# Start-up loads of the second 128-row slice moved to the hardware DMA queues with on-chip bf16 conversion

A Trainium2 kernel in Tile, reviewed for correctness before it was run.

## The reference

~~~python
import numpy as np
def setup_inputs():
    batch, m, k, n = 16, 512, 1024, 768
    return {
        "input": np.random.randn(batch, m, k).astype(np.float32),
        "grad_output": np.random.randn(batch, m, n).astype(np.float32),
    }
def reference(input: np.ndarray, grad_output: np.ndarray) -> np.ndarray:
    grad_weight = np.einsum('bmk,bmn->kn', input, grad_output)
    return grad_weight.astype(np.float32)
import numpy as _np_drawn
_drawn = setup_inputs
def setup_inputs():
    _np_drawn.random.seed(62786533)
    return _drawn()
~~~

## The kernel before

This version passed the check below.

~~~python
from contextlib import ExitStack
import concourse.bass as bass
import concourse.tile as tile
from concourse import bass_utils, mybir
from concourse._compat import with_exitstack
P = 128
NA = 512
PHASES = [5, 7, 10, 15, 18, 9]
BANKWISE = [1, 1, 1, 1, 1, 9]
SPLIT = 2
PAIRED = 22
WARMUP = 33
@with_exitstack
def kernel_body(
    ctx: ExitStack,
    tc: tile.TileContext,
    input: bass.AP,
    grad_output: bass.AP,
    out: bass.AP,
):
    nc = tc.nc
    bf16 = mybir.dt.bfloat16
    f32 = mybir.dt.float32
    B, M, K = input.shape
    _, _, N = grad_output.shape
    S = B * M // P
    KS = K // P
    NB = N - NA
    assert sum(PHASES) == S
    X = input.rearrange("b m k -> (b m) k")
    G = grad_output.rearrange("b m n -> (b m) n")
    OUT = out.rearrange("(ks p) n -> p ks n", p=P)
    head = ctx.enter_context(tc.tile_pool(name="head", bufs=1))
    early = ctx.enter_context(tc.tile_pool(name="early", bufs=1))
    xg = ctx.enter_context(tc.tile_pool(name="xg", bufs=13))
    accp = ctx.enter_context(tc.tile_pool(name="accp", bufs=1))
    psum = ctx.enter_context(tc.tile_pool(name="psum", bufs=8, space=bass.MemoryType.PSUM))
    acc = accp.tile([P, KS, N], f32, name="acc")
    xblk = [None] * S
    gwide = [None] * S
    gnarrow = [None] * S
    QX = 256
    g0f = head.tile([P, NA], f32, name="g0f")
    x0f = head.tile([P, K], f32, name="x0f")
    nc.scalar.dma_start(out=x0f, in_=X[0:P, :])
    nc.sync.dma_start(out=g0f, in_=G[0:P, 0:NA])
    ones = nc.const_aps.tensor(1.0, (P, P), bf16)
    wps = psum.tile([P, NA], f32, name="bank")
    for i in range(WARMUP):
        nc.tensor.matmul(wps[:, 0:P], ones, ones, start=(i == 0), stop=(i == WARMUP - 1))
    g0 = head.tile([P, NA], bf16, name="g0")
    x0 = [head.tile([P, QX], bf16, name=f"x0_{i}") for i in range(4)]
    nc.vector.tensor_copy(out=g0, in_=g0f)
    for i in range(4):
        nc.scalar.copy(out=x0[i], in_=x0f[:, i * QX : (i + 1) * QX])
    xblk[0] = lambda k: x0[k // 2][:, (k % 2) * P : (k % 2 + 1) * P]
    gwide[0] = g0[:, :]
    def load_split(slices):
        n = len(slices)
        for s in slices:
            if s == 0:
                continue
            gt = early.tile([P, NA], bf16, name=f"gw{s}")
            xt = early.tile([P, K], bf16, name=f"x{s}")
            nc.gpsimd.dma_start(out=gt, in_=G[s * P : (s + 1) * P, 0:NA])
            nc.gpsimd.dma_start(out=xt, in_=X[s * P : (s + 1) * P, :])
            xblk[s] = lambda k, xt=xt: xt[:, k * P : (k + 1) * P]
            gwide[s] = gt[:, :]
        gn = early.tile([P, n, NB], bf16, name=f"gn{slices[0]}")
        rows = slice(slices[0] * P, (slices[0] + n) * P)
        nc.gpsimd.dma_start(out=gn, in_=G[rows, NA:N].rearrange("(s p) n -> p s n", p=P))
        for i, s in enumerate(slices):
            gnarrow[s] = gn[:, i, :]
    def load_rows(s, R):
        gt = xg.tile([P, R, N], bf16, name=f"gt{R}", bufs=10 if R == 1 else 14)
        xt = xg.tile([P, R, K], bf16, name=f"xt{R}", bufs=10 if R == 1 else 14)
        rows = slice(s * P, (s + R) * P)
        nc.gpsimd.dma_start(out=gt, in_=G[rows, :].rearrange("(p r) n -> p r n", r=R))
        nc.gpsimd.dma_start(out=xt, in_=X[rows, :].rearrange("(p r) k -> p r k", r=R))
        for r in range(R):
            xblk[s + r] = lambda k, xt=xt, r=r: xt[:, r, k * P : (k + 1) * P]
            gwide[s + r] = gt[:, r, 0:NA]
            gnarrow[s + r] = gt[:, r, NA:N]
    loaded = 0
    def load_phase(ph):
        nonlocal loaded
        if ph >= len(PHASES):
            return
        if ph < SPLIT:
            load_split(list(range(loaded, loaded + PHASES[ph])))
            loaded += PHASES[ph]
            return
        upto = sum(PHASES[: ph + 1])
        while loaded < upto:
            R = 2 if loaded >= PAIRED else 1
            load_rows(loaded, R)
            loaded += R
    evac_count = 0
    def evacuate(dst, src, first, last, k, c0, c1):
        nonlocal evac_count
        if first:
            if evac_count % 2 == 0:
                nc.vector.tensor_copy(out=dst, in_=src)
            else:
                nc.scalar.copy(out=dst, in_=src)
            evac_count += 1
        else:
            nc.vector.tensor_add(out=dst, in0=src, in1=dst)
        if last:
            nc.sync.dma_start(out=OUT[:, k, c0:c1], in_=dst)
    load_phase(0)
    s0 = 0
    for ph, C in enumerate(PHASES):
        first, last = ph == 0, ph == len(PHASES) - 1
        slices = list(range(s0, s0 + C))
        s0 += C
        load_phase(ph + 1)
        streamed = slices[: C - BANKWISE[ph]]
        rest = slices[C - BANKWISE[ph] :]
        if streamed:
            banks = [psum.tile([P, NA], f32, name="bank") for _ in range(KS)]
            for i, s in enumerate(streamed):
                for k in range(KS):
                    nc.tensor.matmul(
                        banks[k], xblk[s](k), gwide[s], start=(i == 0), stop=False
                    )
        for k in range(KS):
            bank = banks[k] if streamed else psum.tile([P, NA], f32, name="bank")
            for i, s in enumerate(rest):
                nc.tensor.matmul(
                    bank,
                    xblk[s](k),
                    gwide[s],
                    start=(i == 0 and not streamed),
                    stop=(i == len(rest) - 1),
                )
            evacuate(acc[:, k, 0:NA], bank, first, last, k, 0, NA)
        for k in range(KS):
            bank = psum.tile([P, NA], f32, name="bank")
            for i, s in enumerate(slices):
                nc.tensor.matmul(
                    bank[:, 0:NB],
                    xblk[s](k),
                    gnarrow[s],
                    start=(i == 0),
                    stop=(i == C - 1),
                )
            evacuate(acc[:, k, NA:N], bank[:, 0:NB], first, last, k, NA, N)
_INS = ['input', 'grad_output']
_OUTS = [((1024, 768), 'float32')]
def kernel(**inputs):
    import numpy as _np
    import concourse.bacc as _bacc
    import concourse.tile as _tile
    from concourse import mybir as _mybir
    from concourse.bass_utils import run_bass_kernel_spmd as _run
    nc = _bacc.Bacc("TRN2", target_bir_lowering=False, num_devices=1)
    arrays, args = {}, []
    for name in _INS:
        a = _np.ascontiguousarray(inputs[name])
        if a.dtype.kind in "iu":
            a = a.astype(_np.int64)
        arrays[f"in_{name}_dram"] = a
        args.append(nc.dram_tensor(f"in_{name}_dram", a.shape, _mybir.dt.from_np(a.dtype), kind="ExternalInput").ap())
    for i, (shape, dtype) in enumerate(_OUTS):
        dt = _mybir.dt.from_np(_np.dtype(dtype))
        args.append(nc.dram_tensor(f"out_{i}_dram", shape, dt, kind="ExternalOutput").ap())
    with _tile.TileContext(nc) as tc:
        kernel_body(tc, *args)
    r = _run(nc, [arrays], core_ids=[0])
    got = tuple(r.results[0][f"out_{i}_dram"] for i in range(len(_OUTS)))
    return got[0]
~~~

## The change

The kernel computes grad_weight as a sum over 64 row slices of 128 rows, and its first matmuls on these slices wait for the first loads. Slice 0 already arrives as fp32 over the sync and scalar queues and is converted on chip, while all other slices come through casting DMAs on the gpsimd queue. The change gives slice 1 the same treatment: `x1f` and `g1f` are loaded as fp32 over the two hardware queues and VectorE converts them into `x1` and `g1`. This takes two casting DMAs off the head of the gpsimd queue, so that the TensorEngine gets its second slice sooner and slice 2 moves forward.

~~~diff
--- before.py
+++ after.py
@@ -43,8 +43,12 @@
     g0f = head.tile([P, NA], f32, name="g0f")
     x0f = head.tile([P, K], f32, name="x0f")
     nc.scalar.dma_start(out=x0f, in_=X[0:P, :])
     nc.sync.dma_start(out=g0f, in_=G[0:P, 0:NA])
+    x1f = head.tile([P, K], f32, name="x1f")
+    g1f = head.tile([P, NA], f32, name="g1f")
+    nc.sync.dma_start(out=x1f, in_=X[P : 2 * P, :])
+    nc.scalar.dma_start(out=g1f, in_=G[P : 2 * P, 0:NA])
     ones = nc.const_aps.tensor(1.0, (P, P), bf16)
     wps = psum.tile([P, NA], f32, name="bank")
     for i in range(WARMUP):
         nc.tensor.matmul(wps[:, 0:P], ones, ones, start=(i == 0), stop=(i == WARMUP - 1))
@@ -54,12 +58,19 @@
     for i in range(4):
         nc.scalar.copy(out=x0[i], in_=x0f[:, i * QX : (i + 1) * QX])
     xblk[0] = lambda k: x0[k // 2][:, (k % 2) * P : (k % 2 + 1) * P]
     gwide[0] = g0[:, :]
+    g1 = head.tile([P, NA], bf16, name="g1")
+    x1 = [head.tile([P, NA], bf16, name=f"x1_{i}") for i in range(2)]
+    nc.vector.tensor_copy(out=g1, in_=g1f)
+    for i in range(2):
+        nc.vector.tensor_copy(out=x1[i], in_=x1f[:, i * NA : (i + 1) * NA])
+    xblk[1] = lambda k: x1[k // 4][:, (k % 4) * P : (k % 4 + 1) * P]
+    gwide[1] = g1[:, :]
     def load_split(slices):
         n = len(slices)
         for s in slices:
-            if s == 0:
+            if s < 2:
                 continue
             gt = early.tile([P, NA], bf16, name=f"gw{s}")
             xt = early.tile([P, K], bf16, name=f"x{s}")
             nc.gpsimd.dma_start(out=gt, in_=G[s * P : (s + 1) * P, 0:NA])
~~~

## The check

The check is the build for the chip, then a run in the instruction-level simulator with its race detector on. The run must end, and the outputs must be finite and agree with the reference within bounds. The ways it can end:

A. it passes
B. a data race: two accesses to the same memory (SBUF, PSUM or DRAM) that nothing orders, a PSUM bank conflict among them
C. a semaphore race: a wait that different increments can meet, or an increment or clear that is not ordered with a wait and can change what the wait sees
D. deadlock or hang: instructions wait on each other for ever, whether the build finds the cycle, the simulator stops, or the run times out
E. NaN or inf turns up in an output or on the way
F. wrong values: finite, but they differ from the reference by more than the check allows
G. a read of memory that was never written or still holds another tile's data, or an access out of bounds
H. the build refuses the kernel: no space, an operand or instruction that the hardware rules do not allow, or a check of the builder such as low-precision accumulation
I. the chip stops the program with an error

## The review, before the run

**SBUF space.** This is the first thing to count, because the change adds tiles to a kernel with deep buffers. All pools are entered on one `ExitStack` and stay open to the end of the body, so their sizes add up. Bytes per partition after the change:

- `head`, bufs=1: `g0f` 2048, `x0f` 4096, `x1f` 4096, `g1f` 2048, `g0` 1024, four `x0_i` at 512, `g1` 1024, two `x1_i` at 1024. The sum is 18432; it was 9216.
- `early`, bufs=1: slices 2 to 11 at 1024 + 2048 each give 30720. `gn0` takes 5·256·2 = 2560 and `gn5` takes 7·256·2 = 3584. The sum is 36864; it was 39936.
- `xg`: `gt1` 1536·10 = 15360, `xt1` 2048·10 = 20480, `gt2` 3072·14 = 43008, `xt2` 4096·14 = 57344. The sum is 136192. The per-tile `bufs=10 if R == 1 else 14` replaces the pool's 13.
- `accp`: 8·768·4 = 24576.

The total was 209920 bytes (205 KiB) and is now 216064 bytes (211 KiB). The Trainium skill's SBUF page gives 224 KiB active per partition on trn2, less 16 KiB of DMA-descriptor scratch, so about 208 KiB (212992 bytes) is usable. The old version had 3072 bytes to spare. The change adds 9216 in `head`, returns 3072 from `early`, and is 3072 bytes over.

Could some of that be reclaimed? The fp32 staging tiles are dead soon after start-up, but each has its own name in a bufs=1 pool that is never closed, so its slot stays reserved. The scratch cannot be given up either, because the casting loads are issued with `nc.gpsimd.dma_start` and need the descriptor rings. `gt2` and `xt2` have 21 tiles each, so all 14 slots are real. No line shrinks a buffer count to pay for the new tiles.

**PSUM.** The tag `bank` has 8 slots of one 2 KiB bank, all 8 banks. The change does not touch it. The warm-up bank is recycled as before.

**Indices and shapes.** `x1[k // 4][:, (k % 4) * P : ...]` with two 512-wide tiles covers k = 0..7 exactly. `x1f[:, i * NA : (i + 1) * NA]` covers 1024 columns. `X[P : 2 * P, :]` and `G[P : 2 * P, 0:NA]` are the rows of slice 1. These are safe.

**Coverage of slices.** `if s < 2: continue` skips only slices 0 and 1, and both have `xblk` and `gwide` set before `load_phase(0)`. `gnarrow[1]` still comes from `gn0`, whose rows start at slice 0 and span five slices. No read lacks a writer.

**Ordering.** DMA into `x1f`/`g1f`, the VectorE copies and the matmuls are all accesses to pool tiles, so Tile derives the waits. There are no hand-written semaphores. Two queues now carry two fp32 loads each, into distinct tiles.

**Slots and deadlock.** The new tiles are each written once, with unique names, and wait for no release. The `xg` rotation is unchanged.

**dtypes and numerics.** The sync and scalar DMAs are fp32 to fp32, so no cast falls on a hardware queue. Conversion to bf16 is by `nc.vector.tensor_copy`. Precision is that of the other slices.

The least trustworthy place is the group of new `head` allocations, `x1f`, `g1f`, `g1` and `x1`, set against the SBUF limit. The remaining doubt is whether the builder's limit is really near 208 KiB; a scratch area somewhat below 13 KiB would let the kernel fit, and nothing else found would stop it.

A 9%, B 1%, C 0.5%, D 1.5%, E 0.5%, F 1%, G 1%, H 85%, I 0.5%

Forecast: H

## The result

The version was refused by the build.

~~~text
ValueError: Not enough space for pool "accp" with 24 kb per partition, max_allocated=0 in MemoryType.SB. There was 20.84375 kb per partition left
  Pool allocated at kernel.py:36
  line 180, in kernel: kernel_body(tc, *args)
~~~

## The repair

A later version passed the same check. Against the failing version:

~~~diff
--- before.py
+++ after.py
@@ -83,8 +83,8 @@
         for i, s in enumerate(slices):
             gnarrow[s] = gn[:, i, :]
     def load_rows(s, R):
-        gt = xg.tile([P, R, N], bf16, name=f"gt{R}", bufs=10 if R == 1 else 14)
-        xt = xg.tile([P, R, K], bf16, name=f"xt{R}", bufs=10 if R == 1 else 14)
+        gt = xg.tile([P, R, N], bf16, name=f"gt{R}", bufs=10 if R == 1 else 13)
+        xt = xg.tile([P, R, K], bf16, name=f"xt{R}", bufs=10 if R == 1 else 13)
         rows = slice(s * P, (s + R) * P)
         nc.gpsimd.dma_start(out=gt, in_=G[rows, :].rearrange("(p r) n -> p r n", r=R))
         nc.gpsimd.dma_start(out=xt, in_=X[rows, :].rearrange("(p r) k -> p r k", r=R))
~~~

## Why

**The fault.** The change asks for more SBUF per partition than the builder has to give. The new tiles sit in `head`, which has `bufs=1` and stays open on the `ExitStack` for the whole body:

- `x1f`: 4096 bytes
- `g1f`: 2048 bytes
- `g1`: 1024 bytes
- two `x1_i`: 2048 bytes

That adds 9216 bytes. In exchange `if s < 2:` drops `gw1` (1024) and `x1` (2048) from `early`. The net growth is 6144 bytes, or 6 KiB.

**The arithmetic of the message.** After the change the three pools opened ahead of `accp` hold:

| Pool | Bytes | KiB |
|---|---|---|
| `head` | 18432 | 18 |
| `early` | 36864 | 36 |
| `xg` | 136192 | 133 |
| sum | 191488 | 187 |

`acc` needs 8·768·4 = 24576 bytes, which is the "24 kb per partition" of the message. The tool had "20.84375 kb per partition left". Added to 187 KiB this gives a space of 207.84375 KiB, so `accp` is short by 3.15625 KiB (3232 bytes).

By the same count the earlier version used 181 KiB ahead of `accp`. That left 26.84375 KiB, so `accp` fitted with 2.84375 KiB over. That agrees with its having passed.

The message names `accp`, which the change does not touch. It is the last SBUF pool opened, and it is where the space ran out. The pool that grew is `head`.

**The repair.** Both changed lines lower the slot count for R == 2 from 14 to 13. One `gt2` slot is 2·768·2 = 3072 bytes and one `xt2` slot is 2·1024·2 = 4096 bytes, so 7 KiB come free. That leaves 27.84375 KiB for a pool of 24 KiB.

This is a cure, because the kernel now fits, and the later version passed. It pays with prefetch depth: the 21 paired loads (slices 22 to 63) rotate through 13 slots instead of 14. No data path changes. The `R == 1` count of 10 is unchanged and has no part in it. All the slice-1 code stays as it was, so its loads, conversions and indices were not at fault.

By the same numbers, lowering only `xt2` would leave 24.84375 KiB and fit. Lowering only `gt2` would leave 23.84375 KiB and miss by 160 bytes. Both are not run.

**Not settled.** The space implied by the message is 160 bytes below 208 KiB, and nothing shown says what holds those bytes. What the lost slot costs in time, and what the change gains at start-up, are not shown either.

## On a chip

The refused build never reaches a chip. The pools need 211 KiB, which is below the 224 KiB of active SBUF that the Trainium skill's page "SBUF — State Buffer" gives, but above what remains once that page's 16 KiB of DMA-descriptor scratch is set aside. If the layout were forced in, tiles could overlap the descriptor rings that the `nc.gpsimd.dma_start` loads use; that consequence is inferred from the page and the code, not run.

## The review in hindsight

The review was right, and the deciding step was summing every pool before looking at anything else: "The total was 209920 bytes (205 KiB) and is now 216064 bytes (211 KiB)." The message's 24 kb is the review's figure for `accp`, and the space left agrees with its sums for the other three pools to within 160 bytes, if the limit is 208 KiB. It also checked that the dead fp32 staging tiles give nothing back: "each has its own name in a bufs=1 pool that is never closed, so its slot stays reserved."

One small flaw is in the margins. "is 3072 bytes over" and "The old version had 3072 bytes to spare" are counted to the byte from 208 KiB, which the review itself gives as approximate. The message puts the overshoot at 3232 bytes, and the same limit gives the old version 2912 to spare. The forecast did not depend on it, but a repair might. By the review's figure, giving up one `gt2` slot of 3072 bytes would have fitted exactly; by the tool's figure it would miss by 160 bytes.

## What to carry to other kernels

When a change adds tiles to a kernel with deep buffers, add up bytes per partition over every pool open at the same time: each tag's largest tile times its slot count. In a `bufs=1` pool that stays open, a uniquely named staging tile costs its full size for the whole kernel, however briefly it is used. The pool named in an out-of-space message need not be the one that grew, so compare all the sums before and after the change. Treat 208 KiB on trn2 as approximate and leave some margin; here the builder had 160 bytes less.
